# A change to a kernel

A Trainium2 kernel in raw Bass. Each change is traced through the code before it is run; then its result is given, and at the end why.

## The inputs

From the reference program:

~~~python
D_MODEL = 1024
BATCH = 1
SEQ = 512
DEPTH = 1
N_META = 16
CHUNK = 64
N_PAD = CHUNK - N_META
GLA_HEADS = 4
GLA_DK = 128
GLA_DV = 256
GLA_KEY = GLA_HEADS * GLA_DK
GLA_VAL = GLA_HEADS * GLA_DV
GATE_RANK = 16
GATE_TAU = 16.0
SSM_WIDTH = D_MODEL
SSM_GROUP = 16
SSM_GROUPS = SSM_WIDTH // SSM_GROUP
SSM_STATE = 64
D_FF = 4 * D_MODEL
EPS = 1e-6
Q_END = GLA_KEY
K_END = Q_END + GLA_KEY
V_END = K_END + GLA_VAL
R_END = V_END + GLA_VAL
A_END = R_END + GATE_RANK
U_END = A_END + SSM_WIDTH
G1_END = U_END + D_MODEL
IN_WIDTH = G1_END + D_MODEL
N_HEADS = 8
QK_NOPE_DIM = 64
QK_ROPE_DIM = 32
V_HEAD_DIM = 64
Q_LORA_RANK = 384
KV_LORA_RANK = 256
ROPE_BASE = 10000.0
Q_BLOCK = 128
QK_DIM = QK_NOPE_DIM + QK_ROPE_DIM
ATTN_WIDTH = N_HEADS * V_HEAD_DIM
CONV_CHANNELS = 512
CONV_KERNEL = 31
N_GROUPS = 4
EXPERTS_PER_GROUP = 8
TOP_K_IN_GROUP = 2
D_EXPERT = 128
IN_COLS = Q_LORA_RANK + KV_LORA_RANK + QK_ROPE_DIM + 2 * CONV_CHANNELS + 2 * D_MODEL
def setup_inputs(seed=0):
    out = dict(first_inputs(seed))
    for name, value in second_inputs(seed + 1).items():
        if name != "x":
            out[name + "_2"] = value
    return out
def setup_inputs(seed=0):
    import zlib
    import numpy as np
    out = dict(_drawn_inputs(seed))
    spreads = {}
    factors = {'a_re': 8.0,
     'b_re': 3.301,
     'b_im': 3.365,
     'c_re': 3.314,
     'c_im': 3.359,
     'b_glu': 4.515,
     'ada_b_2': 5.447,
     'norm1_g_2': 8.0,
     'norm2_g_2': 8.0,
     'q_norm_g_2': 8.0,
     'w_uq_2': 4.716,
     'kv_norm_g_2': 8.0,
     'conv_b_2': 8.0,
     'conv_ln_g_2': 8.0,
     'conv_ln_b_2': 8.0,
     'router_group_b_2': 8.0,
     'router_expert_b_2': 8.0,
     'final_norm_g_2': 2.754}
    for name, (base, spread) in spreads.items():
        noise = np.random.default_rng([zlib.crc32(name.encode()), seed]).standard_normal(out[name].shape)
        drawn = base * np.exp(spread * noise) if base else spread * noise
        out[name] = __import__('jax').numpy.asarray(drawn.astype(out[name].dtype))
    for name, factor in factors.items():
        out[name] = (out[name] * factor).astype(out[name].dtype)
    return out
~~~

## The kernel

This version passes the check below. Parts that the changes do not touch are left out, as marked.

~~~python
from contextlib import ExitStack
import math
import numpy as np
import concourse.bass as bass
from concourse import mybir
F32 = mybir.dt.float32
I32 = mybir.dt.int32
U32 = mybir.dt.uint32
F32R = mybir.dt.float32r
BF16 = mybir.dt.bfloat16
ALU = mybir.AluOpType
ACT = mybir.ActivationFunctionType
# ... lines 13 to 36 left out
PLAN = ([("k", i) for i in range(2)] + [("v", i) for i in range(4)] + [("q", i) for i in range(2)]
# ... lines 38 to 68 left out
UNIT = {p: n for n, p in enumerate(PLAN)}
# ... lines 70 to 79 left out
    def sig(self, *names):
        self.n += 1
        for name in names:
            self.table[name] = (self.sem, self.n)
        return self.sem, 1
    def own(self):
        return self.sem, self.n
    def end(self, *name):
        self.table[name] = (self.sem, self.n)
    def wait_ge(self, sem, value):
        if value > self.met.get(sem.name, 0):
            self.g.wait_ge(sem, value)
            self.met[sem.name] = value
class Banks:
    def __init__(self, banks):
        self.banks, self.place = banks, {}
# ... lines 96 to 100 left out
        before = self.tenant.get(i)
# ... lines 102 to 105 left out
    def close(self, *tile):
        self.open.discard(tile)
        i = self.place[tile]
        self.order.remove(i)
        self.order.append(i)
    def at(self, *tile):
        return self.banks[self.place[tile]][:, :]
def program(nc, W, wmoe, mcst, vecs, cst, xT, wal, wgu, bc, rw, posr, posc, xslot, yslot, prep, bbar, ushuf, yshuf, out):
    ctx = ExitStack()
    with ctx:
        MUL, ADD, SUB, MAX = ALU.mult, ALU.add, ALU.subtract, ALU.max
        def semaphore(name):
# ... lines 118 to 124 left out
        res_landed = [semaphore(f"res_landed{i}") for i in range(2)]
# ... lines 126 to 141 left out
        def at(*name):
            if not counted:
                return values.get(name, (pe_done, 0))
            return values[name]
# ... lines 146 to 149 left out
        banks = Banks([ctx.enter_context(nc.psum_tensor(f"bank{i}", [128, 512], F32)) for i in range(8)])
# ... lines 151 to 165 left out
        def vec(name):
            o, n = VOFF[name]
            return vt[:, o:o + n]
# ... lines 169 to 191 left out
        own = tile("own_group", 4744, 8)
# ... lines 193 to 206 left out
        mh, ml, gtmp = tile("m_high", 0, 8, 512, dt=F32R), tile("m_low", 29712, 8, 512, dt=F32R), tile("glu_tmp", 13312, 4, 512)
        X, nrm, Z = tile("x", 4096, 8, 512), tile("norm_tmp", 8192, 4, 512), tile("z", 10240, 8, 512)
# ... lines 209 to 211 left out
        hh, hl = tile("h_high", 0, 8, 512, dt=F32R), tile("h_low", 14336, 8, 512, dt=F32R)
        fh, fl, adab = tile("f_high", 18432, 16, 512, dt=F32R), tile("f_low", 26624, 16, 512, dt=F32R), tile("ada_sum", 34816, 2048)
        cact = small[:, 0:8]
        ada = [adat[:, 8 * k:8 * k + 8] for k in range(6)]
# ... lines 216 to 259 left out
        TK, TC = (slice(0, 256), slice(256, 512)), (slice(0, 2), slice(2, 4))
# ... lines 261 to 295 left out
        def tensor(g):
            p = Tally(g, pe_done, values)
            banks.begin()
            def fresh(*tile_):
                b, before = banks.take(*tile_)
                if before:
                    p.wait_ge(*at("free", *before))
                return b
            def mm(o, l, r, first, last_):
                return g.matmul(o, l, r, start=first, stop=last_, skip_group_check=True)
            def three(o, wh, wl, xh, xl, first, last_):
                mm(o, wh, xh, first, False)
                mm(o, wh, xl, False, False)
                return mm(o, wl, xh, False, last_)
            def weights(n, nk, size):
                return [wst[:, side(n), z, 0:size].rearrange("p (k m) -> p k m", k=nk) for z in range(2)]
            def linear(name, i, cuts, nk=8, size=2048, each=None, beside=None, after=None):
                n = UNIT[name, i]
                wh, wl = weights(n, nk, size)
                per = size // nk // 128
                p.wait_ge(*at("low", n))
                if each and i == 0:
                    grown = [(j, tag, xh, xl, fresh(name, j, tag)[:, 0:xh.shape[2]]) for j in range(per) for tag, xh, xl in cuts]
                    for k in range(nk):
                        p.wait_ge(*at(each, k))
                        for j, tag, xh, xl, b in grown:
                            m = slice(128 * j, 128 * j + 128)
                            t = three(b, wh[:, k, m], wl[:, k, m], xh[:, k, :], xl[:, k, :], k == 0, k == nk - 1)
                            if k == nk - 1:
                                t.then_inc(*p.sig((name, j, tag), ("used", n)))
                        if beside and k:
                            beside(k - 1)
                    for j, tag, *_ in grown:
                        banks.close(name, j, tag)
                    if beside:
                        beside(nk - 1)
                    return
                for j in range(per):
                    m = slice(128 * j, 128 * j + 128)
                    for tag, xh, xl in cuts:
                        b = fresh(name, per * i + j, tag)[:, 0:xh.shape[2]]
                        for k in range(nk):
                            t = three(b, wh[:, k, m], wl[:, k, m], xh[:, k, :], xl[:, k, :], k == 0, k == nk - 1)
                            if k == nk - 1:
                                t.then_inc(*p.sig((name, per * i + j, tag), ("used", n)))
                            if after:
                                after(nk * j + k)
                        banks.close(name, per * i + j, tag)
# ... lines 344 to 362 left out
            for half in range(2):
                for kg in range(2):
                    n = UNIT["v", 2 * half + kg]
                    wh, wl = weights(n, 4, 2048)
# ... lines 367 to 522 left out
            for i in range(4):
                linear("glua", i, [(0, gh, gl)])
                linear("glub", i, [(0, gh, gl)])
                if i in (1, 2):
                    linear("zs", i + 1, xr)
            p.end("end", "glu", "pe")
            def sum_by_token(name, x, k=7, first=0):
                b = fresh(name) if k == first else banks.at(name)
                p.wait_ge(*at(name, "square", k))
                for m in range(4):
                    t = mm(b[:, m:m + 1], x[:, 128 * m:128 * m + 128], ones[:, 0:1], k == first and m == 0, k == 7)
                t.then_inc(*p.sig((name,), (name, "summed", k)))
                if k == 7:
                    banks.close(name)
            def spread_scale(name):
                b = fresh(name, "scale")
                p.wait_ge(*at("inverse", name))
                for m in range(4):
                    t = mm(b[:, 128 * m:128 * m + 128], rt4[:, m:m + 1].to_broadcast([128, 128]), ident, True, True)
                t.then_inc(*p.sig((name, "scale")))
                banks.close(name, "scale")
            def sum_half(name, z, x, first=True, last=True):
                b = fresh(name, z) if first else banks.at(name, z)
                for m in range(2):
                    t = mm(b[:, m:m + 1], x[:, 128 * m:128 * m + 128], ones[:, 0:1], first and m == 0, last)
                t.then_inc(*p.sig((name, z)))
                if last:
                    banks.close(name, z)
            def spread_half(name, z):
                b = fresh(name, "scale", z)
                p.wait_ge(*at("inverse", name, z))
                for m in range(2):
                    t = mm(b[:, 128 * m:128 * m + 128], rt4[:, 2 * z + m:2 * z + m + 1].to_broadcast([128, 128]), ident, True, True)
                t.then_inc(*p.sig((name, "scale", z)))
                banks.close(name, "scale", z)
            def in_halves(name, xh, xl, rows, beside):
                for z in range(2):
                    for i in range(2):
                        n = UNIT[name, i]
                        wh, wl = weights(n, 8, 2048)
                        p.wait_ge(*at("low", n))
                        grown = [fresh(name, 2 * i + j, z)[:, 0:256] for j in range(2)]
                        for k in range(8):
                            p.wait_ge(*at(rows, k, z))
                            for j in range(2):
                                m = slice(128 * j, 128 * j + 128)
                                t = three(grown[j], wh[:, k, m], wl[:, k, m], xh[:, k, TK[z]], xl[:, k, TK[z]], k == 0, k == 7)
                                if k == 7:
                                    t.then_inc(*p.sig((name, 2 * i + j, z), ("used", n)))
# ... lines 572 to 582 stand in the diff
                    t = mm(b[:, j:j + 1], adab[:, 128 * j:128 * j + 128], ones[:, 0:1], True, True)
                    if j == 15:
# ... lines 585 to 596 stand in the diff
                            for m in range(4):
                                t = mm(b[:, m:m + 1], x2[:, 128 * m:128 * m + 128], ones[:, 0:1], m == 0, m == 3)
                            t.then_inc(*p.sig(("ffn_pre",)))
                            banks.close("ffn_pre")
                        if (hf, i) == (1, 7):
                            p.end("end", "f1", "pe")
                    else:
                        c, kg = (i - 8) // 2, (i - 8) % 2
                        n = UNIT["f2", 8 * hf + i - 8]
                        wh, wl = weights(n, 8, 2048)
                        p.wait_ge(*at("low", n))
                        p.wait_ge(*at("f_split", 16 * hf + 8 * kg + 7))
                        for j in range(2):
                            b = fresh("f2", hf, 2 * c + j) if kg == 0 else banks.at("f2", hf, 2 * c + j)
                            for k in range(8):
                                t = three(b, wh[:, k, 128 * j:128 * j + 128], wl[:, k, 128 * j:128 * j + 128],
                                          fh[:, 8 * kg + k, :], fl[:, 8 * kg + k, :], kg == 0 and k == 0, kg == 1 and k == 7)
                                if k == 7:
                                    t.then_inc(*p.sig(("f2", hf, 2 * c + j), ("used", n), ("f_read", hf)))
                                if column:
                                    column(8 * j + k)
                            if kg:
                                banks.close("f2", hf, 2 * c + j)
                    n = UNIT["f1", 8 * hf + i] if i < 8 else UNIT["f2", 8 * hf + i - 8]
                    column = None
                    if PLAN[n + 1][0] == "ada" and PLAN[n + 1][1] % 8 == 7:
                        p.wait_ge(*at("ada_sum", PLAN[n + 1][1]))
                        column = modulation(PLAN[n + 1][1] // 8)
            def row_sum(k, z):
                p.wait_ge(*at("attn_pre", "square", k, z))
                sum_half("attn_pre", z, mt[:, k, TK[z]], k == 0, k == 7)
            for z in range(2):
                for kg in range(2):
                    n = UNIT["f2", 14 + kg]
                    wh, wl = weights(n, 8, 2048)
                    p.wait_ge(*at("low", n))
                    if (z, kg) == (1, 0):
                        p.wait_ge(*at("ada_sum", 23))
                        column = modulation(2)
                    for j in range(2):
                        b = fresh("f2", 1, 6 + j, z) if kg == 0 else banks.at("f2", 1, 6 + j, z)
                        for k in range(8):
                            t = three(b[:, 0:256], wh[:, k, 128 * j:128 * j + 128], wl[:, k, 128 * j:128 * j + 128],
                                      fh[:, 8 * kg + k, TK[z]], fl[:, 8 * kg + k, TK[z]], kg == 0 and k == 0, kg == 1 and k == 7)
                            if k == 7:
                                t.then_inc(*p.sig(("f2", 1, 6 + j, z), ("used", n), ("f_read", 1)))
# ... lines 643 to 648 left out
                        if (z, kg, j) == (1, 0, 0):
                            p.wait_ge(*at("ffn_post", "square", 7, 0))
# ... lines 651 to 657 left out
            def second_half(z, i, k):
                if (z, i, k) == (0, 0, 3):
                    p.wait_ge(*at("ffn_post", "square", 7, 1))
# ... lines 661 to 694 left out
            wh, wl = weights(nkv, 2, 2048)
            p.wait_ge(*at("low", nkv))
# ... lines 697 to 714 left out
            for m in range(4):
# ... lines 716 to 719 left out
                t.then_inc(*p.sig(("v2", m), ("used", nkv)))
# ... lines 721 to 904 left out
        def scalar(g):
# ... lines 906 to 911 left out
            def next_high(name, i):
                k = ORDER[UNIT[name, i]] + 1
                if k < len(SPL):
                    high(SPL[k])
# ... lines 916 to 1052 left out
            def spread(cb):
# ... lines 1054 to 1058 left out
                for k in range(2):
                    for e in range(2):
                        r = slice(64 * e, 64 * e + 64)
                        x = BB[r, k, 64 * cb:64 * cb + 64].rearrange("p (q h) -> p q h", q=4)
                        g.activation(BZ2[r, :, 128 * k + e:128 * k + e + 121:8], x, ACT.Copy, scale=1.0 - 2 * k).then_inc(*a.sig(("b_spread", cb)))
            def moduli(cb):
                if cb > 1:
                    a.wait_ge(*at("scanned", cb - 2))
                g.activation(RHO[:, cb % 2, :, 1:65], rho8[:, 4 * cb:4 * cb + 4].unsqueeze(2).to_broadcast([128, 4, 64]), ACT.Copy).then_inc(
                    *a.sig(("moduli", cb)))
            def weights_turned(cb):
                for k in range(2):
                    a.wait_ge(*at("gt", cb, k))
                    g.activation(GT[:, cb % 2, k, :], banks.at("gt", cb, k), ACT.Copy).then_inc(*a.sig(("free", "gt", cb, k), ("g_turned", cb, k)))
            def toeplitz(cb):
# ... lines 1074 to 1077 left out
                for k in range(8):
                    g.activation(o[:, :, k], banks.at("kt", cb)[:, 0:128], ACT.Copy, scale=own[:, k:k + 1]).then_inc(
                        *a.sig(("free", "kt", cb), ("toeplitz", cb)))
            def across_out(cb):
# ... lines 1082 to 1084 left out
                for e in range(2):
                    a.wait_ge(*at("across", cb, e))
                    g.activation(YA[z][:, e::2, :], banks.at("across", cb, e)[:, 0:256].rearrange("p (q c) -> p q c", q=4), ACT.Copy).then_inc(
# ... lines 1088 to 1090 left out
            def gelu_square(cb):
                a.wait_ge(*at("y", cb))
                g.activation(YB[cb % 2], U[:, cb, :, 2:66], ACT.Square, scale=math.sqrt(0.044715)).then_inc(*a.sig(("gelu_square", cb)))
# ... lines 1094 to 1123 left out
            def mixed_high(lo):
                for k in range(lo, lo + 4):
                    g.activation(in_chunks(gh[:, k, :]), by_token(k), ACT.Copy).then_inc(*a.sig(("g_high", k)))
# ... lines 1127 to 1130 left out
            for i in range(1, 4):
# ... lines 1132 to 1136 left out
                if i == 2:
                    a.wait_ge(*at("end", "ssm", "dve"))
                    a.wait_ge(*at("r_gated", 7))
                    for k in range(8):
                        g.activation(oh[:, k, :], O[:, k, :], ACT.Copy).then_inc(*a.sig(("o_high", k)))
# ... lines 1142 to 1152 left out
            for i in range(4):
                next_high("glua", i)
                next_high("glub", i)
                for j in (2 * i, 2 * i + 1):
# ... lines 1157 to 1164 left out
                    g.activation(mh[:, j, :], SZ[:, j, :], ACT.Copy).then_inc(*a.sig(("m_high", j)))
                if i in (1, 2):
                    next_high("zs", i + 1)
                    for j in (2 * i + 2, 2 * i + 3):
                        a.wait_ge(*at("zs", j, 0))
                        a.wait_ge(*at("glua_out", j - 4))
                        g.activation(sgz[j % 4], banks.at("zs", j, 0), ACT.Sigmoid).then_inc(*a.sig(("free", "zs", j, 0), ("zs_out", j)))
            a.end("end", "glu", "act")
            def square(name, k, x):
                if k > 2:
# ... lines 1175 to 1181 stand in the diff
                    a.wait_ge(*at(name, "added", j - 2))
                g.activation(nrm[:, 2, :] if j == 0 else nrm[:, j % 2, :], x, ACT.Square).then_inc(*a.sig((name, "to_add", j)))
            def root_table():
                g.activation(small[:, 40:41], eps, ACT.Sqrt).then_inc(*a.sig())
            def root_half(name, z):
                a.wait_ge(*at(name, z))
                g.activation(rt4[:, TC[z]], banks.at(name, z)[:, 0:2], ACT.Sqrt, scale=1.0 / 1024, bias=eps).then_inc(*a.sig(("free", name, z), ("root", name, z)))
            def root_by_token(name):
                a.wait_ge(*at(name))
                g.activation(rt4, banks.at(name)[:, 0:4], ACT.Sqrt, scale=1.0 / 1024, bias=eps).then_inc(*a.sig(("free", name), ("root", name)))
# ... lines 1192 to 1216 stand in the diff
                        if hf:
                            a.wait_ge(*at("f_read", 0))
                        g.activation(fh[:, j % 16, :], nrm[:, 2 * z, :], ACT.Square).then_inc(*a.sig(("f_high", j)))
                for i in range(8 - hf):
                    next_high("f2", 8 * hf + i)
                    if i % 2 == 0:
                        continue
                    for j in (i - 1, i):
                        if hf == 0:
                            if j == 0:
                                a.wait_ge(*at("ffn_pre", "x_summed", 7))
                            a.wait_ge(*at("f2", 0, j))
                            g.activation(Z[:, j, :], banks.at("f2", 0, j), ACT.Copy).then_inc(*a.sig(("free", "f2", 0, j), ("f2_half", j)))
                        else:
                            a.wait_ge(*at("f2_out", j))
                            square_to_add("ffn_post", j, Z[:, j, :])
                    if hf and i == 5:
                        root_table()
            def last_square(j, z):
                a.wait_ge(*at("f2_out", j, z))
                square_half("ffn_post", j, z, Z[:, j, TK[z]])
# ... lines 1238 to 1240 left out
            def x_squares(z):
                for k in range(8):
                    a.wait_ge(*at("attn_pre", "x", k, z))
                    a.wait_ge(*at("end", "f1", "pe"))
                    g.activation(mt[:, k, TK[z]], X[:, k, TK[z]], ACT.Square).then_inc(*a.sig(("attn_pre", "square", k, z)))
            def h_high(k, z):
                a.wait_ge(*at("h2_value", k, z))
                g.activation(hh2[:, k, TK[z]], mt[:, k, TK[z]], ACT.Identity, bias=ada[0][:, k:k + 1]).then_inc(*a.sig(("h2_high", k, z)))
            def conv_rows(i, z):
                for j in (2 * i, 2 * i + 1):
                    a.wait_ge(*at("cin", j, z))
                    g.activation(CA[:, j, TK[z]], banks.at("cin", j, z)[:, 0:256], ACT.Copy).then_inc(*a.sig(("free", "cin", j, z), ("cin_out", j)))
# ... lines 1253 to 1258 left out
            root_half("attn_pre", 0)
# ... lines 1260 to 1289 left out
            for i in range(3):
                next_high("lat", i)
                for j in (2 * i, 2 * i + 1):
                    if j < 5:
                        a.wait_ge(*at("lat", j, 0))
                        g.activation(LAT[:, j, :], banks.at("lat", j, 0), ACT.Copy).then_inc(*a.sig(("free", "lat", j, 0), ("lat_out", j)))
            sqs = [acc[:, 0, :], acc[:, 1, :], nrm[:, 0, :], nrm[:, 1, :], nrm[:, 2, :]]
            for k in range(5):
                a.wait_ge(*at("lat_out", k))
                g.activation(sqs[k], LAT[:, k, :], ACT.Square).then_inc(*a.sig(("lat_square", k)))
# ... lines 1300 to 1305 left out
            for name, lo, n, h in (("q_ms", 0, 3, qlh), ("kv_ms", 3, 2, kvh)):
# ... lines 1307 to 1311 left out
                for k in range(n):
                    a.wait_ge(*at("lat_value", lo + k))
                    g.activation(h[:, k, :], LAT[:, lo + k, :], ACT.Copy).then_inc(*a.sig(("lat_high", lo + k)))
# ... lines 1315 to 1321 left out
            for i in range(2):
                next_high("uq", i)
                for h in range(4 * i, 4 * i + 4):
                    j, e = 4 * i + 2 + (h % 4) // 2, h % 2
                    a.wait_ge(*at("uq", j, 0))
                    g.activation(QH[0:64, h, :], banks.at("uq", j, 0)[64 * e:64 * e + 64, :], ACT.Copy).then_inc(
                        *a.sig(("free", "uq", j, 0), ("nope_ready",)))
            next_high("kv", 0)
            for h in range(8):
                a.wait_ge(*at("kh", h // 2))
                g.activation(KH[0:64, h, :], banks.at("kh", h // 2)[64 * (h % 2):64 * (h % 2) + 64, :], ACT.Copy).then_inc(
# ... lines 1333 to 1339 left out
            def probs_out(h):
                for kb in range(4):
# ... lines 1342 to 1344 left out
                    g.activation(PT[4 * (h % 2) + kb], banks.at("pt", h, kb), ACT.Copy).then_inc(*a.sig(("free", "pt", h, kb), ("probs_t", h)))
# ... lines 1346 to 1487 left out
        def low(t, g, n):
            t.wait_ge(*at("high", n))
            hi = wst[:, side(n), 0, :].bitcast(F32)
            g.tensor_tensor(wst[:, side(n), 1, :], ringt[:, n % RING, :], hi, SUB).then_inc(*t.sig(("low", n), ("released", n)))
        def vector(g):
            v = Tally(g, dve_done, values)
            def next_low(name, i):
                k = ORDER[UNIT[name, i]] + 1
                if k < len(SPL) and SPL[k] not in POOL_LOW:
                    low(v, g, SPL[k])
# ... lines 1498 to 1785 left out
            def scan(cb):
# ... lines 1787 to 1794 left out
                g.tensor_tensor(t[2], s[0], e[:, 1], MUL).then_inc(*v.sig(("free", "sx", cb, 0)))
                v.wait_ge(*at("sx", cb, 1))
                g.tensor_tensor(t[1], s[1], e[:, 1], MUL).then_inc(*v.sig())
                g.tensor_tensor(t[3], s[1], e[:, 0], MUL).then_inc(*v.sig(("free", "sx", cb, 1)))
                v.wait_ge(*v.own())
                g.tensor_tensor(Zs[:, 0, :], tr[:, 0, :], tr[:, 1, :], ADD).then_inc(*v.sig())
                g.tensor_tensor(Zs[:, 1, :], tr[:, 2, :], tr[:, 3, :], SUB).then_inc(*v.sig())
# ... lines 1802 to 1819 left out
                g.tensor_tensor(SX[:, z, 1, :], flat[:, 256:512], flat[:, 768:1024], SUB).then_inc(*v.sig(("states", cb)))
# ... lines 1821 to 1864 left out
            for k in range(8):
                v.wait_ge(*at("o_high", k))
                g.tensor_tensor(ol[:, k, :], O[:, k, :], oh[:, k, :].bitcast(F32), SUB).then_inc(*v.sig(("o_split", k)))
            for k in range(8):
                v.wait_ge(*at("g_high", k))
                v.wait_ge(*v.own())
                g.tensor_tensor(in_chunks(gl[:, k, :]), by_token(k), in_chunks(gh[:, k, :].bitcast(F32)), SUB).then_inc(*v.sig(("g_split", k)))
            next_low("zs", 1)
            for i in range(4):
                next_low("og", i)
# ... lines 1875 to 1879 left out
            for i in range(4):
                next_low("glua", i)
# ... lines 1882 to 1886 left out
                next_low("glub", i)
                for j in (2 * i, 2 * i + 1):
# ... lines 1889 to 1895 left out
                    g.tensor_tensor(ml[:, j, :], SZ[:, j, :], mh[:, j, :].bitcast(F32), SUB).then_inc(*v.sig(("m_split", j)))
                if i in (1, 2):
                    next_low("zs", i + 1)
            v.end("end", "glu", "dve")
            def sums(name, j):
                if j:
                    v.wait_ge(*at(name, "to_add", j))
                    g.tensor_tensor(nrm[:, 2, :], nrm[:, 2, :], nrm[:, j % 2, :], ADD).then_inc(*v.sig((name, "added", j), (name, "square", j)))
                    v.wait_ge(*v.own())
            def sums_half(name, j, z):
# ... lines 1906 to 1912 stand in the diff
                g.reciprocal(rt4[:, TC[z]], rt4[:, TC[z]]).then_inc(*v.sig(*([] if times is not None else [("inverse", name, z)])))
                if times is not None:
                    v.wait_ge(*v.own())
                    g.tensor_tensor(rt4[:, TC[z]], rt4[:, TC[z]], times[:, TC[z]], MUL).then_inc(*v.sig(("inverse", name, z)))
            def residual_half(name, after, z, gain, then=None, beside=None):
                scale = banks.at(after, "scale", z)[:, 0:256]
                v.wait_ge(*at(after, "scale", z))
                for k in range(10):
                    if k < 8:
                        if name == "ffn_pre" and z == 0 and k % 4 == 0:
                            v.wait_ge(res_landed[k // 4], 16)
                        if name == "ffn_pre":
                            v.wait_ge(*at("wo_out", k) if k < 4 else at("wo_out", k, z))
                        v.wait_ge(*v.own())
                        g.scalar_tensor_tensor(out=Z[:, k, TK[z]], in0=Z[:, k, TK[z]], scalar=gain[:, k:k + 1], in1=scale, op0=MUL, op1=MUL).then_inc(
                            *v.sig((name, "z", k, z), ("free", after, "scale", z)))
                        if k % 2 == 0:
                            v.wait_ge(*v.own())
                            g.tensor_tensor(X[:, k, TK[z]], X[:, k, TK[z]], Z[:, k, TK[z]], ADD).then_inc(*v.sig((name, "x", k, z)))
                    if then and k > 1:
                        then(k - 2)
                    if beside:
                        beside(k)
            def inverse_by_token(name, times=None):
                v.wait_ge(*at("root", name))
                g.reciprocal(rt4, rt4).then_inc(*v.sig(*([] if times is not None else [("inverse", name)])))
# ... lines 1939 to 1975 stand in the diff
            def ada_begin(n):
                q, k = PLAN[n][1] // 8, PLAN[n][1] % 8
                u = ringt[:, n % RING, :]
                v.wait_ge(*landed(n))
                if k == 0:
                    if q:
                        v.wait_ge(*at("ada", q - 1))
                    g.tensor_scalar(adab, u, cact[:, 0:1], None, MUL).then_inc(*v.sig(("released", n)))
                else:
                    v.wait_ge(*at("ada_sum", PLAN[n][1] - 1))
                    g.scalar_tensor_tensor(out=adab, in0=u, scalar=cact[:, k:k + 1], in1=adab, op0=MUL, op1=ADD).then_inc(*v.sig(("released", n)))
                v.end("ada_sum", PLAN[n][1])
            def ada_end(n):
                q = PLAN[n][1] // 8
# ... lines 1990 to 2002 stand in the diff
                        break
                    if hf or i:
                        next_low(*PLAN[n])
                    if i < 8:
                        for j in (2 * (8 * hf + i), 2 * (8 * hf + i) + 1):
                            r, s = nrm[:, 2 * (j % 2), :], nrm[:, 2 * (j % 2) + 1, :]
                            v.wait_ge(*at("f1", j, 0))
                            g.tensor_scalar(r, banks.at("f1", j, 0), 0.0, None, MAX).then_inc(
                                *v.sig(("free", "f1", j, 0), ("relu", j)))
# ... lines 2012 to 2014 left out
                            v.wait_ge(*at("f_high", j))
                            g.tensor_tensor(fl[:, j % 16, :], s, fh[:, j % 16, :].bitcast(F32), SUB).then_inc(*v.sig(("f_split", j)))
                        if (hf, i) == (1, 1):
                            v.wait_ge(*at("ffn_pre"))
                            g.tensor_scalar(rx, banks.at("ffn_pre")[:, 0:4], 1.0 / 1024, eps, MUL, ADD).then_inc(*v.sig(("free", "ffn_pre")))
                            v.wait_ge(*v.own())
                            g.reciprocal(rx, rx).then_inc(*v.sig())
                    elif i % 2 and hf and i < 15:
                        for j in (i - 9, i - 8):
                            v.wait_ge(*at("f2", 1, j))
                            v.wait_ge(*at("f2_half", j))
                            g.tensor_tensor(Z[:, j, :], Z[:, j, :], banks.at("f2", 1, j), ADD).then_inc(*v.sig(("free", "f2", 1, j), ("f2_out", j)))
                            sums("ffn_post", j)
                    if summed:
                        ada_end(summed)
                        if beside:
                            ada_begin(n + 1)
                    summed = n + 1 if beside and PLAN[n + 1][1] % 8 == 7 else None
            def last_row(j, z):
                v.wait_ge(*at("f2", 1, j, z))
                v.wait_ge(*at("f2_half", j))
                g.tensor_tensor(Z[:, j, TK[z]], Z[:, j, TK[z]], banks.at("f2", 1, j, z)[:, 0:256], ADD).then_inc(
# ... lines 2037 to 2042 left out
            def h_value(k, z):
                v.wait_ge(*at("attn_pre", "x", k, z))
                g.scalar_tensor_tensor(out=mt[:, k, TK[z]], in0=X[:, k, TK[z]], scalar=g1[:, k:k + 1], in1=banks.at("attn_pre", "scale", z)[:, 0:256],
                                       op0=MUL, op1=MUL).then_inc(*v.sig(("h2_value", k, z), ("free", "attn_pre", "scale", z)))
            def h_split(k, z):
                v.wait_ge(*at("h2_high", k, z))
                g.scalar_tensor_tensor(out=hl2[:, k, TK[z]], in0=mt[:, k, TK[z]], scalar=ada[0][:, k:k + 1], in1=hh2[:, k, TK[z]].bitcast(F32),
                                       op0=ADD, op1=SUB).then_inc(*v.sig(("h2_split", k, z), ("h2_split", k)))
# ... lines 2051 to 2070 left out
            for gs, name, sc in ((g1, "norm1_g_2", ada[1]), (g2, "norm2_g_2", ada[4])):
                g.tensor_scalar(gs, sc, 1.0, None, ADD).then_inc(*v.sig())
                v.wait_ge(*v.own())
                g.tensor_tensor(gs, gs, vec(name), MUL).then_inc(*v.sig())
# ... lines 2075 to 2077 left out
            def between(k):
                if k == 1:
                    sums_half("ffn_post", 7, 1)
                if k == 4:
                    z_squares(1)
                if k == 6:
                    inverse_half("ffn_post", 1, rx)
# ... lines 2085 to 2092 left out
            def convolve(c):
# ... lines 2094 to 2098 left out
                for k in range(31):
                    i = CU[:, c, k:k + 512]
                    if k == 0:
                        v.wait_ge(*v.own())
                        g.tensor_scalar(grown, i, cw[:, c, 0:1], vec("conv_b_2")[:, c:c + 1], MUL, ADD).then_inc(*v.sig())
# ... lines 2104 to 2123 left out
            g.tensor_scalar(PR, PR, PI_IN, -PI_IN, ALU.min, MAX).then_inc(*v.sig(("angles",)))
# ... lines 2125 to 2363 left out
                    g.tensor_tensor(XL[z][:, k, :], b, XH[z][:, k, :].bitcast(F32), SUB).then_inc(*v.sig(("free", "xt", n, hf), ("xt_split", n, hf)))
            def turn_hidden(n, pr):
                z = pr % 2
                v.wait_ge(*at("th_high", n, pr))
                g.tensor_tensor(TL[:, z, :], banks.at("th", n, pr)[:, 0:256], TH[:, z, :].bitcast(F32), SUB).then_inc(
# ... lines 2369 to 2377 left out
                g.tensor_tensor(d[:, 0], d[:, 0], gu[:, :, 1, :], MUL).then_inc(*v.sig(("free", "gu", n, pr)))
                v.wait_ge(*v.own())
                g.tensor_tensor(d[:, 0], d[:, 0], c, MUL).then_inc(*v.sig(("hidden", n, pr)))
            def add_back(m):
                v.wait_ge(*at("xtk_out", 3))
                v.wait_ge(back_landed[m], 16)
                g.tensor_tensor(HT[:, m, 0:1024], HT[:, m, 0:1024], XTK[:, m, :], ADD).then_inc(*v.sig(("residual", m)))
# ... lines 2385 to 2433 left out
            for m in range(4):
                v.wait_ge(*at("residual", m))
# ... lines 2436 to 2442 left out
        def gpsimd(g):
            q = Tally(g, pool_done, values)
            def next_low(name, i):
                k = ORDER[UNIT[name, i]] + 1
                if k < len(SPL) and SPL[k] in POOL_LOW:
                    q.wait_ge(*q.own())
                    low(q, g, SPL[k])
# ... lines 2450 to 2458 left out
            for k in (1, 3, 5, 7):
                q.wait_ge(*at("xn_high", k))
                q.wait_ge(*q.own())
                g.tensor_tensor(xnl[:, k, :], HT0[:, k, :], xnh[:, k, :].bitcast(F32), SUB).then_inc(*q.sig(("xn", k)))
# ... lines 2463 to 2490 left out
            q.wait_ge(*q.own())
            g.memset(RHO[:, :, :, 0:1], 0.0).then_inc(*q.sig())
            g.memset(BZ2, 0.0).then_inc(*q.sig(("spread_zero",)))
            gate_r(1)
            gate_r(2)
            next_low("r", 3)
            gate_r(3)
# ... lines 2498 to 2516 stand in the diff
                if k:
                    q.wait_ge(*q.own())
                    g.tensor_tensor(x2, x2, Z[:, k % 2, :], ADD).then_inc(*q.sig(("ffn_pre", "x_summed", k)))
            residual_half("attn_pre", 0)
            residual_half("attn_pre", 1)
            q.wait_ge(*at("h2_split", 7))
            q.wait_ge(*q.own())
            g.memset(CU[:, :, 0:30], 0.0).then_inc(*q.sig(("conv_zero",)))
            for name, n in (("cin", 4), ("lat", 3), ("ga", 4), ("gc", 4)):
                for i in range(n):
                    next_low(name, i)
            q.wait_ge(*at("end", "gates", "pe"))
            next_low("uq", 0)
# ... lines 2530 to 2532 left out
            next_low("uq", 1)
            for c in range(4):
                q.wait_ge(*at("conv_sig", c))
                q.wait_ge(*q.own())
                g.tensor_tensor(CO[:, c, :], CO[:, c, :], nrm[:, c % 3, :], MUL).then_inc(*q.sig(("conv_silu", c)))
            def gather(c):
# ... lines 2539 to 2542 left out
                elif c < RING:
                    q.wait_ge(*at("low", max(n for n in SPL if n % RING == c)))
# ... lines 2545 to 2565 left out
        def sync(g):
# ... lines 2567 to 2626 left out
            for i in range(2):
                g.dma_start(X[:, 4 * i:4 * i + 4, :], xT[:, 4 * i:4 * i + 4, 16:NT]).then_inc(res_landed[i], 16)
# ... lines 2629 to 2693 left out
    own = p[:, None] % 8 == np.arange(8)[None, :]
    return np.concatenate([c[n] for n, _ in CST] + [own], axis=1).astype(np.float32), m.astype(np.float32)
def layout(a):
# ... lines 2697 to 2747 left out
    three = lambda w: w.reshape(-1, 128, w.shape[1]).transpose(1, 0, 2)
# ... lines 2749 to 2768 left out
~~~

## The check

Each version is built for the chip and then run in the instruction-level simulator with its race detector on. The run must end, and the outputs must be finite and agree with the reference within bounds. A version can fail by a data race, a semaphore race, a deadlock, NaN or inf, wrong values, a read of memory that it has not written, or a refusal by the build. The simulator fills memory that was never written with NaN and refuses most reads of bytes that still belong to an earlier tile.

## Change 1, to the kernel above

~~~diff
--- before.py
+++ after.py
@@ -572,11 +572,25 @@
                             beside(z, i, k)
                         for j in range(2):
                             banks.close(name, 2 * i + j, z)
-            for i in range(4):
+            for i in range(2):
                 linear("wo", i, [(0, mh, ml)], each="m_split")
+            for z in range(2):
+                for i in range(2, 4):
+                    n = UNIT["wo", i]
+                    wh, wl = weights(n, 8, 2048)
+                    p.wait_ge(*at("low", n))
+                    for j in range(2):
+                        b = fresh("wo", 2 * i + j, z)[:, 0:256]
+                        for k in range(8):
+                            t = three(b, wh[:, k, 128 * j:128 * j + 128], wl[:, k, 128 * j:128 * j + 128], mh[:, k, TK[z]], ml[:, k, TK[z]], k == 0, k == 7)
+                        t.then_inc(*p.sig(("wo", 2 * i + j, z), ("used", n)))
+                        banks.close("wo", 2 * i + j, z)
+                        if (z, i, j) == (1, 2, 0):
+                            p.wait_ge(*at("mix_post", "square", 7, 0))
+                            sum_half("mix_post", 0, nrm[:, 2, TK[0]])
+                        if (z, i, j) == (1, 2, 1):
+                            spread_half("mix_post", 0)
             p.end("end", "wo", "pe")
-            sum_by_token("mix_post", nrm[:, 2, :], first=7)
-            spread_scale("mix_post")
             def modulation(q):
                 b = fresh("ada", q)
                 def column(j):
@@ -585,12 +599,19 @@
                         t.then_inc(*p.sig(("ada", q)))
                         banks.close("ada", q)
                 return column
+            def wo_second(z, i, k):
+                if (z, i, k) == (0, 0, 3):
+                    p.wait_ge(*at("mix_post", "square", 7, 1))
+                    sum_half("mix_post", 1, nrm[:, 2, TK[1]])
+                if (z, i, k) == (0, 0, 6):
+                    spread_half("mix_post", 1)
             column = None
+            in_halves("f1", hh, hl, "h_split", wo_second)
             for hf in range(2):
-                for i in range(16 - 2 * hf):
+                for i in range(2 - 2 * hf, 16 - 2 * hf):
                     if i < 8:
                         n = 8 * hf + i
-                        linear("f1", n, [(0, hh, hl)], each="h_split", after=column)
+                        linear("f1", n, [(0, hh, hl)], after=column)
                         if (hf, i) == (1, 0):
                             b = fresh("ffn_pre")
                             p.wait_ge(*at("ffn_pre", "x_summed", 7))
@@ -1175,7 +1196,7 @@
                     a.wait_ge(*at(name, "summed", k - 3))
                 g.activation(nrm[:, k % 3, :], x, ACT.Square).then_inc(*a.sig((name, "square", k)))
             def square_half(name, j, z, x):
-                a.wait_ge(*at(name, "added", j - 2))
+                a.wait_ge(*(at(name, "added", j - 2, z) if (name, j) in (("mix_post", 6), ("mix_post", 7)) else at(name, "added", j - 2)))
                 g.activation(nrm[:, j % 2, TK[z]], x, ACT.Square).then_inc(*a.sig((name, "to_add", j, z)))
             def square_to_add(name, j, x):
                 if j > 2:
@@ -1192,25 +1213,50 @@
             a.wait_ge(*at("end", "glu", "pe"))
             a.wait_ge(*at("end", "glu", "dve"))
             g.activation(cact, vec("c_2"), ACT.Sigmoid).then_inc(*a.sig(("c_sig",)))
-            for i in range(4):
+            for i in range(2):
                 next_high("wo", i)
-                if i == 3:
-                    root_table()
                 for j in (2 * i, 2 * i + 1):
                     b = banks.at("wo", j, 0)
                     a.wait_ge(*at("wo", j, 0))
                     square_to_add("mix_post", j, b)
                     g.activation(Z[:, j, :], b, ACT.Copy).then_inc(*a.sig(("free", "wo", j, 0), ("wo_out", j)))
-            root_by_token("mix_post")
-            next_high("f1", 0)
-            a.wait_ge(*at("end", "wo", "pe"))
+            next_high("wo", 2)
+            root_table()
+            def wo_rows(j, z):
+                b = banks.at("wo", j, z)[:, 0:256]
+                a.wait_ge(*at("wo", j, z))
+                square_half("mix_post", j, z, b)
+                g.activation(Z[:, j, TK[z]], b, ACT.Copy).then_inc(*a.sig(("free", "wo", j, z), ("wo_out", j, z)))
+            def x_high(k, z):
+                a.wait_ge(*at("ffn_pre", "x", k, z))
+                g.activation(hh[:, k, TK[z]], X[:, k, TK[z]], ACT.Identity, scale=vec("g_ffn_pre")[:, k:k + 1]).then_inc(*a.sig(("h_high", k, z)))
+            for j in range(4, 8):
+                wo_rows(j, 0)
+            root_half("mix_post", 0)
+            wo_rows(4, 1)
+            wo_rows(5, 1)
+            next_high("wo", 3)
+            wo_rows(6, 1)
             for k in range(8):
-                a.wait_ge(*at("ffn_pre", "x", k))
-                g.activation(hh[:, k, :], X[:, k, :], ACT.Identity, scale=vec("g_ffn_pre")[:, k:k + 1]).then_inc(*a.sig(("h_high", k)))
+                x_high(k, 0)
+                if k == 3:
+                    wo_rows(7, 1)
+                if k == 5:
+                    next_high("f1", 0)
+            root_half("mix_post", 1)
+            for k in range(8):
+                x_high(k, 1)
+            def f_rows(j, z):
+                a.wait_ge(*at("relu", j, z))
+                g.activation(fh[:, j, TK[z]], nrm[:, 2 * (j % 2), TK[z]], ACT.Square).then_inc(*a.sig(("f_high", j, z)))
+            for z in range(2):
+                for j in range(4):
+                    f_rows(j, z)
+                    if (z, j) == (1, 1):
+                        next_high("f1", 1)
             for hf in range(2):
-                for i in range(8):
-                    if hf or i:
-                        next_high("f1", 8 * hf + i)
+                for i in range(2 - 2 * hf, 8):
+                    next_high("f1", 8 * hf + i)
                     for j in (2 * (8 * hf + i), 2 * (8 * hf + i) + 1):
                         z = j % 2
                         a.wait_ge(*at("relu", j))
@@ -1906,7 +1952,7 @@
                 if j:
                     v.wait_ge(*at(name, "to_add", j, z))
                     g.tensor_tensor(nrm[:, 2, TK[z]], nrm[:, 2, TK[z]], nrm[:, j % 2, TK[z]], ADD).then_inc(
-                        *v.sig((name, "added", j, z), (name, "added", j), (name, "square", 7, z)))
+                        *v.sig((name, "added", j, z), (name, "square", 7, z)))
                     v.wait_ge(*v.own())
             def inverse_half(name, z, times=None):
                 v.wait_ge(*at("root", name, z))
@@ -1939,37 +1985,31 @@
                 if times is not None:
                     v.wait_ge(*v.own())
                     g.tensor_tensor(rt4, rt4, times, MUL).then_inc(*v.sig(("inverse", name)))
-            def residual(name, after, gain, then=None, times=None):
-                inverse_by_token(after, times)
-                scale = banks.at(after, "scale")
-                v.wait_ge(*at(after, "scale"))
-                for k in range(10):
-                    if k == 0:
-                        v.wait_ge(res_landed[0], 16)
-                        v.wait_ge(*v.own())
-                    elif k == 4:
-                        v.wait_ge(res_landed[1], 16)
-                    if k < 8:
-                        if name == "ffn_pre":
-                            v.wait_ge(*at("wo_out", k))
-                        g.scalar_tensor_tensor(out=Z[:, k, :], in0=Z[:, k, :], scalar=gain[:, k:k + 1], in1=scale, op0=MUL, op1=MUL).then_inc(
-                            *v.sig((name, "z", k), ("free", after, "scale")))
-                        if k % 2 == 0:
-                            v.wait_ge(*v.own())
-                            g.tensor_tensor(X[:, k, :], X[:, k, :], Z[:, k, :], ADD).then_inc(*v.sig((name, "x", k)))
-                    if then and k > 1:
-                        then(k - 2)
-            def split_h(k):
-                if k == 0:
-                    v.wait_ge(*at("end", "wo", "pe"))
-                v.wait_ge(*at("h_high", k))
-                g.scalar_tensor_tensor(out=hl[:, k, :], in0=X[:, k, :], scalar=vec("g_ffn_pre")[:, k:k + 1], in1=hh[:, k, :].bitcast(F32),
-                                       op0=MUL, op1=SUB).then_inc(*v.sig(("h_split", k)))
-            for i in range(4):
+            def split_x(k, z):
+                v.wait_ge(*at("h_high", k, z))
+                g.scalar_tensor_tensor(out=hl[:, k, TK[z]], in0=X[:, k, TK[z]], scalar=vec("g_ffn_pre")[:, k:k + 1], in1=hh[:, k, TK[z]].bitcast(F32),
+                                       op0=MUL, op1=SUB).then_inc(*v.sig(("h_split", k, z)))
+            for i in range(2):
                 next_low("wo", i)
                 for j in (2 * i, 2 * i + 1):
                     sums("mix_post", j)
-            residual("ffn_pre", "mix_post", vec("g_mix_post"), split_h)
+            next_low("wo", 2)
+            for j in range(4, 8):
+                sums_half("mix_post", j, 0)
+            inverse_half("mix_post", 0)
+            sums_half("mix_post", 4, 1)
+            def between(k):
+                if k == 1:
+                    sums_half("mix_post", 5, 1)
+                if k == 5:
+                    next_low("wo", 3)
+                if k == 6:
+                    sums_half("mix_post", 6, 1)
+            residual_half("ffn_pre", "mix_post", 0, vec("g_mix_post"), lambda k: split_x(k, 0), between)
+            sums_half("mix_post", 7, 1)
+            next_low("f1", 0)
+            inverse_half("mix_post", 1)
+            residual_half("ffn_pre", "mix_post", 1, vec("g_mix_post"), lambda k: split_x(k, 1))
             v.wait_ge(*at("c_sig"))
             g.tensor_tensor(cact, cact, vec("c_2"), MUL).then_inc(*v.sig())
             v.wait_ge(*v.own())
@@ -1990,13 +2030,28 @@
                 v.wait_ge(*at("ada", q))
                 g.tensor_tensor(adat[:, 16 * q:16 * q + 16], banks.at("ada", q)[:, 0:16], vec("ada_b_2")[:, 16 * q:16 * q + 16], ADD).then_inc(
                     *v.sig(("free", "ada", q), ("modulation", q)))
+            def f_rows(j, z):
+                r, s = nrm[:, 2 * (j % 2), TK[z]], nrm[:, 2 * (j % 2) + 1, TK[z]]
+                v.wait_ge(*at("f1", j, z))
+                g.tensor_scalar(r, banks.at("f1", j, z)[:, 0:256], 0.0, None, MAX).then_inc(
+                    *v.sig(("free", "f1", j, z), ("relu", j, z)))
+                v.wait_ge(*v.own())
+                g.tensor_tensor(s, r, r, MUL).then_inc(*v.sig())
+                v.wait_ge(*v.own())
+                v.wait_ge(*at("f_high", j, z))
+                g.tensor_tensor(fl[:, j, TK[z]], s, fh[:, j, TK[z]].bitcast(F32), SUB).then_inc(*v.sig(("f_split", j)))
+            ada_begin(UNIT["ada", 0])
+            ada_begin(UNIT["ada", 1])
+            for z in range(2):
+                for j in range(4):
+                    f_rows(j, z)
+                    if (z, j) == (1, 1):
+                        next_low("f1", 1)
             summed = None
             for hf in range(2):
-                for i in range(16):
+                for i in range(2 - 2 * hf, 16):
                     n = UNIT["f1", 8 * hf + i] if i < 8 else UNIT["f2", 8 * hf + i - 8]
                     beside = PLAN[n + 1][0] == "ada"
-                    if (hf, i) == (0, 0):
-                        next_low(*PLAN[n])
                     if beside and not summed:
                         ada_begin(n + 1)
                     if (hf, i) == (1, 15):
@@ -2498,19 +2553,15 @@
             for i in range(4):
                 next_low("zg", i)
             next_low("zs", 0)
-            def residual(name):
-                for k in (1, 3, 5, 7):
-                    q.wait_ge(*at(name, "z", k))
-                    q.wait_ge(*q.own())
-                    g.tensor_tensor(X[:, k, :], X[:, k, :], Z[:, k, :], ADD).then_inc(*q.sig((name, "x", k)))
             def residual_half(name, z):
                 for k in (1, 3, 5, 7):
                     q.wait_ge(*at(name, "z", k, z))
                     q.wait_ge(*q.own())
                     g.tensor_tensor(X[:, k, TK[z]], X[:, k, TK[z]], Z[:, k, TK[z]], ADD).then_inc(*q.sig((name, "x", k, z)))
-            residual("ffn_pre")
+            residual_half("ffn_pre", 0)
+            residual_half("ffn_pre", 1)
             q.wait_ge(*at("f_split", 3))
-            q.wait_ge(*at("ffn_pre", "x", 6))
+            q.wait_ge(*at("ffn_pre", "x", 6, 1))
             for k in range(8):
                 q.wait_ge(*q.own())
                 g.tensor_tensor(x2 if k == 0 else Z[:, k % 2, :], X[:, k, :], X[:, k, :], MUL).then_inc(*q.sig())
~~~

### Trace

1. Hunks in order.
 - PE, wo: units 0 and 1 stay whole. Units 2 and 3 run per token half into banks ("wo", 4..7, z), with the mix_post sum and spread of half 0 placed inside.
 - PE, f1: `in_halves("f1", ..., wo_second)` covers units 0 and 1. The loop then starts at i=2 for hf=0.
 - ACT: `square_half` gets a per-half wait for mix_post rows 6 and 7. `wo_rows`, `x_high` and `f_rows` are new, and the `("end", "wo", "pe")` wait is gone.
 - DVE: `("added", j)` is dropped from `sums_half`. `residual` and `split_h` give way to `residual_half` and `split_x`. `f_rows` and two early `ada_begin` calls are added.
 - Pool: the ffn_pre residual runs in halves, and the wait becomes x 6,1.

2. Does `hh` overwrite `mh` too early? Both start at word 0 (8 x 512). `x_high(k, 0)` writes the first half of row k and waits only on ("ffn_pre","x",k,0). That value follows DVE's wait on ("mix_post","scale",0), which PE signals after (z,i,j)=(1,2,1). By then wo 0, 1 and all z=0 matmuls have been issued, and the Trainium skill's TensorE page has matmuls complete in program order. The wo matmuls still to come (6,1 and 7,1) read `mh[:, k, TK[1]]`, which is disjoint. `x_high(k, 1)` follows scale 1, spread inside f1 after every wo matmul. Odd k passes through Pool, which waited on DVE's z. Closed by `v.wait_ge(*at(after, "scale", z))`.

3. `ml` covers words 29712..33808; `fl` rows 0..3 cover 26624..28672. No overlap, and `f_rows` follows f1 in any case. `hl` (14336..18432) touches glu_tmp (13312..15360). ACT waited for the glu ends of PE and DVE before producing any h_high, and `split_x` waits on h_high. Closed.

4. mix_post sums in nrm. Rows 0..3 are whole: j=0 goes to nrm row 2, j=1 to row 1, j=2 to row 0, j=3 to row 1 after added 1. Half rows: (4,z) writes row 0 after added 2 and (5,z) writes row 1 after added 3, both names from `sums`. (6,z) waits on added 4,z and (7,z) on added 5,z, both from `sums_half`. For ffn_post, rows 6 and 7 ask for added 4 and 5, which `sums` still sets (i=9, 11, 13 gives j=0..5). Dropping the unsuffixed name breaks no printed reader. Half 1 of row 2 holds the sum through j=3 when (4,1) is added.

5. Could ACT, DVE and PE wait in a ring?
 - PE: wo0..3; (4..7,0); (4,1); sum 0 after square 7,0; (5,1); spread 0 after inverse 0; (6,1), (7,1); f1.
 - ACT: rows 4..7 of half 0, root 0, (4,1), (5,1), high of f1 0, (6,1), x_high 0..3, (7,1), x_high 4,5, high of f1 1, x_high 6,7, root 1.
 - DVE: sums 4..7 of half 0, inverse 0, sum (4,1), residual of half 0.
 In the residual, k=1 takes to_add (5,1), available since (5,1) precedes scale 0. At k=2, `then(0)` needs h_high(0,0). ACT reaches it after (6,1), whose square needs added 4,1, already done. At k=5, `then(3)` needs h_high(3,0), which precedes (7,1). At k=6, `then(4)` needs h_high(4,0), which follows (7,1), whose square needs added 5,1 from k=1. At k=8, `then(6)` follows high of f1 1. No cycle.

6. Weight staging. Taking two sides (the high body is left out), high of wo 3 follows use of wo 1, so wo 2 and wo 3 are both resident for z=0. High of f1 0 waits on the last `("used", n)` of wo 2, signalled by (5,1), and ACT issues it after `wo_rows(5, 1)`. High of f1 1 waits on (7,1), already consumed. Low of wo 3 comes from `next_low("wo", 2)` before the half sums; low of f1 0 at k=5; low of f1 1 before inverse 1. High of f1 2 waits on use of f1 0 in z=1, complete once relu(1,1) is signalled. DVE lowers it at the same point.

7. Low of f1 0, and so its ring release, now follows both `res_landed` waits. Could the X load sit behind a weight load needing that slot? The sync order before `res_landed[i]` is left out. The weight involved would be RING units beyond f1 0, and nothing printed puts it ahead of X. Left open, with small weight.

8. Inside f1, z=0, i=0: at k=3 PE waits for square 7,1. DVE makes it after h_split(7,0), needing only ACT and Pool. At k=6 PE waits for inverse 1. DVE first does low of f1 1, available from ACT after x_high(5,0), then takes root 1, which ACT makes after x_high(7,0). None of these needs later PE work. f1 z=1 waits on h_split(k,1), which DVE makes before its first `f_rows`.

9. Banks. By close order over eight banks, (4,1), sum 0, (5,1) and scale 0 follow wo0..3. (6,1), (7,1), f1(0,0) and f1(1,0) follow (4..7,0). Sum 1 follows (4,1), scale 1 follows sum 0, f1(2,0) follows (5,1), and f1(3,0) follows scale 0. Each tenant's free name is signalled: ("free","wo",j,0) for j=0..3 by ACT's row loop, ("free","wo",j,z) for j=4..7 by `wo_rows`, ("free",name,z) by `root_half`, ("free",after,"scale",z) by `residual_half`, ("free","f1",j,z) by `f_rows`. Those releases happen without the later PE instruction. The selection body is partly left out, but these lifetimes leave room.

10. Accumulation bits. `sum_half` starts only at m=0; m=1 lands in the same bank with its bit clear and overwrites. The Trainium skill's PSUM page says a start clears the bank's bits but keeps data, so the repeated starts of `spread_half` keep earlier columns. New wo chains have k=0 to 7 in one bank with no other group open there.

11. `f_rows` buffers. j=0 uses nrm rows 0/1 and j=1 uses rows 2/3, per half. Row 2 half 1 is read by PE's sum 1 before f1(1,1) finishes, and DVE waits on f1(1,1) before writing it. Reuse at j+2 follows DVE's wait on f_high(j,z) and its own wait. At the loop's j=4, both halves of row 0 have been squared, since DVE waited on f_high(2,1). Closed.

12. Names. wo_out: `at("wo_out", k) if k < 4 else at("wo_out", k, z)` matches the new signals. x: DVE even, Pool odd, both with z. Pool's ("f_split", 3) now means the z=1 signal, a later point, and x 6,1 follows x 6,0. Z rows 0 and 1 are past their DVE reads by then. The loops ask for relu, f_high and f1 from j=4, where unsuffixed relu and f_high names exist and `linear` signals ("f1", j, 0).

13. Ada. The loop formerly began ada 0 and 1 beside f1 0 and 1 if PLAN alternates; that part is left out. The two explicit calls replace those trips in order. ada 1 landing may need slots of f1 0 or ada 0, both released by then. The second call's wait on ada_sum 0 orders adab. The modulation trigger needs index 7 modulo 8, so trips 0 and 1 lose nothing.

14. Forecast. No fault follows from the printed lines. The riskiest new access is `x_high(k, 0)` writing over `mh` while wo z=1 still runs, closed by the disjoint halves and the scale wait. Residual doubt rests on the unseen sync order and PLAN. The version is expected to pass.

Verdict before the run: it passes the check (chance of passing: 86 in 100).

### Result

The version passed the check. It also gave the right result on a Trainium2 chip.

## Why change 1 passed

A near version deadlocked:

~~~text
DeadlockException: Deadlock detected!
simulate(): machine quiescent with 8 timeline(s) still parked — deadlock:
  Core 0: DVE waits for ACT, ACT waits for DVE.
  Core 0: DVE is stuck at I-11417 (TensorTensor, kernel.py:1955): act_done (Sem101) is 389 and must be >= 390. ACT I-9172 (Activation, kernel.py:1200) would add 1, but ACT is stuck at it; 541 more instructions would add to it.
  Core 0: ACT is stuck at I-9172 (Activation, kernel.py:1200): dve_done (Sem102) is 626 and must be >= 630. DVE I-11417 (TensorTensor, kernel.py:1955) would add 1, but DVE is stuck at it; 962 more instructions would add to it.
[cut]
~~~

From that version to this one:

~~~diff
--- before.py
+++ after.py
@@ -1197,5 +1197,5 @@
                 g.activation(nrm[:, k % 3, :], x, ACT.Square).then_inc(*a.sig((name, "square", k)))
             def square_half(name, j, z, x):
-                a.wait_ge(*at(name, "added", j - 2))
+                a.wait_ge(*(at(name, "added", j - 2, z) if (name, j) in (("mix_post", 6), ("mix_post", 7)) else at(name, "added", j - 2)))
                 g.activation(nrm[:, j % 2, TK[z]], x, ACT.Square).then_inc(*a.sig((name, "to_add", j, z)))
             def square_to_add(name, j, x):
@@ -1237,5 +1237,4 @@
             wo_rows(5, 1)
             next_high("wo", 3)
-            a.wait_ge(*at("end", "wo", "pe"))
             wo_rows(6, 1)
             for k in range(8):
@@ -1954,5 +1953,5 @@
                     v.wait_ge(*at(name, "to_add", j, z))
                     g.tensor_tensor(nrm[:, 2, TK[z]], nrm[:, 2, TK[z]], nrm[:, j % 2, TK[z]], ADD).then_inc(
-                        *v.sig((name, "added", j, z), (name, "added", j), (name, "square", 7, z)))
+                        *v.sig((name, "added", j, z), (name, "square", 7, z)))
                     v.wait_ge(*v.own())
             def inverse_half(name, z, times=None):
~~~

It holds because the half squares of mix_post rows 6 and 7 wait for the row 4 and 5 sums of their own half. `sig` writes `self.table[name] = (self.sem, self.n)`, so a name signalled twice keeps only its last count. That rule comes from the code.

In the near version `sums_half` also signalled `(name, "added", j)` for both halves, so ("mix_post", "added", 4) ended as the count of `sums_half("mix_post", 4, 1)`. ACT's square of (6,0) asked for that count. DVE issues that sum only after the sums of (6,0) and (7,0) and after `inverse_half("mix_post", 0)`, and the sum of (6,0) needs the very square that waits.

The message fits exactly. `dve_done` stood at 626. The sum (6,0), the sum (7,0), the reciprocal and the sum (4,1) bring it to 627, 628, 629 and 630, and ACT wanted 630. DVE in turn wanted `act_done` 390, ACT's next increment. The message gives the instructions and counts; the row numbers are derived from the code.

The line `at(name, "added", j - 2, z) if (name, j) in (("mix_post", 6), ("mix_post", 7))` removes this. Mix rows 4 and 5 still use the plain name, set once by `sums` for rows 2 and 3. The ffn_post rows 6 and 7 likewise use rows 4 and 5 from `sums`. Dropping the extra plain name leaves it unambiguous.

The trace in hindsight. The forecast was right. Step 4 decided it, by matching "(6,z) waits on added 4,z and (7,z) on added 5,z" to `sums_half`; step 5 then ran the ACT and DVE orders without a ring. Step 12 used the rule that a name signalled twice keeps its last count, for ("f_split", 3), but the trace did not state it in general or apply it to the plain "added" name, which is where it broke the near version. Steps 6, 7, 9 and 13 rested partly on left-out lines: the body of `high`, the sync order before `res_landed`, the bank selection and PLAN. The simulator pass settles those doubts for the checker; the separate chip run gave the right result.

To carry over. When a row's work is split into halves, check that every wait for one half's work names that half, because a name signalled by both halves resolves to the later count and can point past the waiting instruction's own consumer.
